# A change to a kernel

A Trainium2 kernel in Tile for eight cores. Each change is traced through the code before it is run; then its result is given, and at the end why.

## The inputs

From the reference program:

~~~python
D_MODEL = 1024
BATCH = 1
SEQ = 1024
DEPTH = 2
N_A_LAYERS = DEPTH // 2
N_B_LAYERS = DEPTH - N_A_LAYERS
MEM_TOKENS = 256
MEM_HEADS = 4
MEM_HEAD_DIM = 64
MEM_WIDTH = MEM_HEADS * MEM_HEAD_DIM
CONV_CH = D_MODEL - MEM_WIDTH
CONV_WIDTH = 31
MIX_WIDTH_A = CONV_CH + MEM_WIDTH
SB_HEADS = 4
SB_HEAD_DIM = 128
SB_WIDTH = SB_HEADS * SB_HEAD_DIM
MIX_WIDTH_B = SB_WIDTH + MEM_WIDTH
Q_BLOCK = 128
N_GROUPS = 4
EXPERTS_PER_GROUP = 4
EXPERT_TOP_K = 2
EXPERT_HIDDEN = D_MODEL // 8
EPS = 1e-6
kernel_name = "yoco_conformer_stickbreak_hmoe"
~~~

The reference program's inputs, by name, type and shape, before any split over the cores:

~~~text
x: bfloat16 [1, 1024, 1024]
mem: bfloat16 [1, 256, 1024]
mem_norm_g: bfloat16 [1024]
mix_norm_g: bfloat16 [2, 1024]
ffn_norm_g: bfloat16 [2, 1024]
w_in_a: bfloat16 [1, 1024, 1792]
conv_w: bfloat16 [1, 31, 768]
conv_ln_g: bfloat16 [1, 768]
conv_ln_b: bfloat16 [1, 768]
w_out_a: bfloat16 [1, 1024, 1024]
w_in_b: bfloat16 [1, 1024, 768]
sb_q_norm_g: bfloat16 [1, 128]
w_out_b: bfloat16 [1, 768, 1024]
kv_norm_g: bfloat16 [1024]
w_kv: bfloat16 [1024, 1024]
sb_k_norm_g: bfloat16 [128]
w_mem_kv: bfloat16 [2, 1024, 512]
mem_q_norm_g: bfloat16 [2, 64]
mem_k_norm_g: bfloat16 [2, 64]
router_g_w: bfloat16 [2, 1024, 4]
router_g_b: bfloat16 [2, 4]
router_e_w: bfloat16 [2, 4, 1024, 4]
router_e_b: bfloat16 [2, 4, 4]
moe_w_in: bfloat16 [2, 4, 4, 1024, 256]
moe_w_down: bfloat16 [2, 4, 4, 128, 1024]
~~~

## The kernel

This version passes the check below.

~~~python
import numpy as np
import ml_dtypes
from concourse import mybir
import concourse.bass as bass
BF = mybir.dt.bfloat16
F32 = mybir.dt.float32
ACT = mybir.ActivationFunctionType
OP = mybir.AluOpType
AX = mybir.AxisListType
G8 = [list(range(8))]
ALL8 = ("core_a", "core_b", "hbm")
EPS = 1e-6
CAP = 32
def input_shard_spec():
    return {
        "x": (None, ALL8, None),
        "conv_w": (None, None, ALL8),
        "moe_w_in": (None, ("core_a", "core_b"), "hbm", None, None),
        "moe_w_down": (None, ("core_a", "core_b"), "hbm", None, None),
    }
def _consts():
    a = np.arange
    t = a(128)
    c = {}
    c["ident"] = np.eye(128)
    c["tl"] = (t[:, None] < t[None, :]).astype(float)
    c["us"] = (t[:, None] > t[None, :]).astype(float)
    c["ones"] = np.ones((128, 128))
    c["sel"] = (t[:, None] // 4 == a(32)[None, :]).astype(float)
    c["pm"] = (t[:, None] % 4 == a(4)[None, :]).astype(float)
    c["cm"] = (t[:, None] % 32 == a(32)[None, :]).astype(float)
    E = np.zeros((128, 4, 36))
    for s in range(4):
        for j in range(31):
            E[j, s, 30 - j + s] = 0.5
    c["E"] = E.reshape(128, 144)
    c["ioc"] = np.broadcast_to(a(32) - 128.0, (128, 32))
    c["dm0"] = (t[:, None] < a(64)[None, :]).astype(float)
    c["dm1"] = (t[:, None] < 64 + a(64)[None, :]).astype(float)
    off, parts, o = {}, [], 0
    for k, v in c.items():
        off[k] = (o, v.shape[1])
        o += v.shape[1]
        parts.append(v)
    return np.concatenate(parts, 1).astype(ml_dtypes.bfloat16), off
def kernel(tc, ins, outs):
    nc = tc.nc
    carr, coff = _consts()
    cdram = nc.inline_tensor(carr, name="kconsts")
    ids = (nc.sync.partition_id(), nc.gpsimd.partition_id())
    most = _model(tc, ins, outs, carr, coff, cdram, ids, 1)
    with tc.If(most > CAP):
        _model(tc, ins, outs, carr, coff, cdram, ids, 128 // CAP)
def _model(tc, ins, outs, carr, coff, cdram, ids, rounds):
    nc = tc.nc
    V, S, T, P, SP = nc.vector, nc.scalar, nc.tensor, nc.gpsimd, nc.sync
    pid, ppid = ids
    with tc.sbuf_pool(name="w", bufs=1) as wp, tc.sbuf_pool(name="a", bufs=1) as ap, \
            tc.sbuf_pool(name="tmp", bufs=2) as tp, tc.psum_pool(name="ps", bufs=4) as pp:
        def bank(dt=F32, shape=None):
            return pp.tile([128, 512] if dt == F32 else [128, 1024], dt, name="bk", tag="bk")
        def acc():
            return pp.tile([128, 512], F32, name="acc", tag="acc")
        def warm(n, lhs=None):
            b = bank()
            lhs = C("ident") if lhs is None else lhs
            for _ in range(n):
                T.matmul(b[0:lhs.shape[1], :], lhsT=lhs, rhs=cst[:, 0:512], start=True, stop=True)
        def small(shape, dt=F32, name="sm", bufs=2, tag=None):
            return tp.tile(shape, dt, name=name, tag=tag or name, bufs=bufs)
        xs = ap.tile([128, 1024], BF, name="xs")
        SP.dma_start(out=xs[:], in_=ins["x"][0])
        cst = wp.tile([128, carr.shape[1]], BF, name="cst")
        SP.dma_start(out=cst[:], in_=cdram[:, :])
        def C(k):
            o, n = coff[k]
            return cst[:, o:o + n]
        memt = ap.tile([128, 2, 1024], BF, name="memt", tag="t4a")
        P.dma_start(out=memt[:], in_=ins["mem"][0].rearrange("(b p) d -> p b d", p=128))
        wa = wp.tile([128, 8, 2, 96], BF, name="wa")
        win = ins["w_in_a"][0].rearrange("(k p) n -> p k n", p=128)
        P.dma_start(out=wa[:, :, 0, :], in_=win[:, :, bass.ds(ppid * 96, 96)])
        P.dma_start(out=wa[:, :, 1, :], in_=win[:, :, bass.ds(ppid * 96 + 768, 96)])
        gr = wp.tile([64, 128], BF, name="gr")
        grow = {"mix0": (0, 8), "mix1": (8, 8), "ffn0": (16, 8), "ffn1": (24, 8), "kv": (32, 8), "memn": (40, 8),
                "clg": (48, 6), "clb": (54, 6), "sbq": (60, 1), "sbk": (61, 1)}
        for n_, (r0, src) in enumerate(((0, ins["mix_norm_g"].rearrange("l (k p) -> (l k) p", p=128)), (40, ins["mem_norm_g"].rearrange("(k p) -> k p", p=128)),
                        (16, ins["ffn_norm_g"].rearrange("l (k p) -> (l k) p", p=128)), (32, ins["kv_norm_g"].rearrange("(k p) -> k p", p=128)),
                        (48, ins["conv_ln_g"][0].rearrange("(k p) -> k p", p=128)), (54, ins["conv_ln_b"][0].rearrange("(k p) -> k p", p=128)),
                        (60, ins["sb_q_norm_g"][0:1, :]), (61, ins["sb_k_norm_g"].rearrange("(k p) -> k p", p=128)))):
            (SP if n_ < 4 else S).dma_start(out=gr[r0:r0 + src.shape[0], :], in_=src)
        eps1 = wp.tile([128, 8], F32, name="mhalf")
        V.memset(eps1[:], -0.5)
        wsm0 = small([128, 8], name="wsm0")
        S.activation(wsm0[:], eps1[:], ACT.Square)
        wb = wp.tile([31, 96], BF, name="wb")
        SP.dma_start(out=wb[:], in_=ins["conv_w"][0])
        wmk = wp.tile([128, 8, 2, 64], BF, name="wmk")
        lsel, hsel = pid // 4, pid % 4
        wmkv = ins["w_mem_kv"].rearrange("l (k p) n -> p (l k) n", p=128)
        for kv in range(2):
            SP.dma_start(out=wmk[:, :, kv, :], in_=wmkv[:, bass.ds(lsel * 8, 8), bass.ds(hsel * 64 + 256 * kv, 64)])
        mg = wp.tile([128, 2, 64], BF, name="mg")
        for i, nm in enumerate(("mem_q_norm_g", "mem_k_norm_g")):
            SP.dma_start(out=mg[:, i, :], in_=ins[nm][bass.ds(lsel, 1), :].to_broadcast([128, 64]))
        wq0 = wp.tile([128, 8, 256], BF, name="wq0", tag="wq")
        SP.dma_start(out=wq0[:], in_=win[:, :, 1536:1792])
        rb = wp.tile([128, 2, 20], BF, name="rb")
        rw = wp.tile([128, 2, 8, 20], BF, name="rw")
        gfr = [wp.tile([128, 1024], BF, name="gfr0", tag="gfr")]
        woa = wp.tile([128, 8, 1024], BF, name="woa", tag="wo")
        wi0 = wp.tile([128, 2, 8, 256], BF, name="wi0")
        wd0 = wp.tile([128, 2, 1024], BF, name="wd0")
        wkv = wp.tile([128, 8, 1024], BF, name="wkv")
        wib = wp.tile([128, 8, 768], BF, name="wib")
        wi, wd = [wi0], [wd0]
        def gated(src, *parts):
            for dst, in_ in parts:
                c_ = dst
                while len(c_.shape) > 2:
                    c_ = c_[:, 0]
                P.tensor_copy(c_[0:1, 0:1], src)
            for dst, in_ in parts:
                SP.dma_start(out=dst, in_=in_)
        def moe_parts(l):
            return [(wi[l][:, e], ins["moe_w_in"][l, 0, e].rearrange("(k p) n -> p k n", p=128)) for e in range(2)] + \
                [(wd[l][:], ins["moe_w_down"][l, 0].rearrange("e p n -> p e n"))]
        def row_parts(w, src, step):
            v = src.rearrange("(k p) n -> p k n", p=128)
            return [(w[:, k:k + step], v[:, k:k + step]) for k in range(0, v.shape[1], step)]
        def collective(out, in_, **kw):
            red = "reduce" in kw
            with tc.collective(replica_groups=G8, shared_outs=[out], shared_ins=[in_] if red else [], sems=1) as cc:
                inc = cc.remote_dma_broadcast_einops(out, in_, remote_sem=cc.sems[0], **kw)
                cc.wait_inc(cc.sems[0], inc, acquire=[out], acquire_for_writing=[in_] if red else [])
        def rsqrt(out, ss, n, width=1):
            t = small([128, width], name="rsq%d" % width)
            V.tensor_scalar(t[:], ss, 1.0 / n, EPS, OP.mult, OP.add)
            P.tensor_tensor(out, t[:], eps1[:, 0:width], OP.pow)
        def row_rstd(x_ap, n):
            junk = small([128, 1024], BF, name="junk", bufs=1)
            ss = small([128, 1], name="ss")
            S.activation(junk[:, 0:n], x_ap, ACT.Square, accum_out=ss[:])
            r_ = small([128, 1], name="rstd")
            rsqrt(r_[:], ss[:], n)
            return r_
        def transpose8(dst, src, gain=None, n=8, eng=None):
            b = bank(BF)
            for k in range(n):
                T.transpose(b[:, 128 * k:128 * k + 128], src[:, 128 * k:128 * k + 128], C("ident"))
            bv = b[:, 0:128 * n].rearrange("p (k t) -> p k t", k=n)
            if gain is None:
                h = n // 2
                V.tensor_copy(dst[:, 0:h], bv[:, 0:h])
                (V.tensor_copy if eng is V else S.copy)(dst[:, h:n], bv[:, h:n])
            else:
                V.tensor_tensor(dst[:], bv, gain.unsqueeze(2).to_broadcast([128, n, 128]), OP.mult)
        front = tc.manual_schedule(engines={mybir.EngineType.PE, mybir.EngineType.Activation, mybir.EngineType.DVE, mybir.EngineType.Pool})
        front.__enter__()
        identf = wp.tile([128, 128], F32, name="identf")
        V.tensor_copy(identf[:], C("ident"))
        def split(src, hi, lo, eng=V):
            S.copy(hi, src)
            eng.tensor_tensor(lo, src, hi, OP.subtract)
        gT = wp.tile([128, 64], F32, name="gT")
        def gain(nm):
            o, n = grow[nm]
            return gT[:, o:o + n]
        hTx = ap.tile([128, 1026], BF, name="hT0")
        hTl = ap.tile([128, 8, 128], BF, name="hTl", tag="da0")
        hTh = hTx[:, 0:1024].rearrange("p (k t) -> p k t", k=8)
        hb_ = bank(BF)
        for k in range(8):
            T.transpose(hb_[:, 128 * k:128 * k + 128], xs[:, 128 * k:128 * k + 128], C("ident"))
        hv = hb_[:].rearrange("p (k t) -> p k t", k=8)
        rx = row_rstd(xs[:], 1024)
        P.tensor_copy(hTx[:, 1024:1025], rx[:])
        P.tensor_tensor(hTx[:, 1025:1026], rx[:], hTx[:, 1024:1025], OP.subtract)
        mT = small([128, 2, 8, 128], BF, name="mT", bufs=1, tag="moexT")
        mms = small([128, 2], name="mms")
        def mem_tr(b):
            b_ = bank(BF)
            for k in range(8):
                T.transpose(b_[:, 128 * k:128 * k + 128], memt[:, b, 128 * k:128 * k + 128], C("ident"))
            for i in range(2):
                (S.copy if b else V.tensor_copy)(mT[:, b, 4 * i:4 * i + 4], b_[:, 512 * i:512 * i + 512].rearrange("p (k t) -> p k t", k=4))
        def mem_sq(b):
            junk = small([128, 1024], BF, name="junk", bufs=1)
            S.activation(junk[:], memt[:, b], ACT.Square, accum_out=mms[:, b:b + 1])
        gb = bank(BF)
        T.transpose(gb[:, 0:62], gr[0:62, :], C("ident")[0:62, 0:62])
        V.tensor_copy(gT[:, 0:62], gb[:, 0:62])
        V.tensor_tensor(hTh[:, 0:4], hv[:, 0:4], gain("mix0")[:, 0:4].unsqueeze(2).to_broadcast([128, 4, 128]), OP.mult)
        for k in range(4, 8):
            S.activation(hTh[:, k], hv[:, k], ACT.Copy, scale=gain("mix0")[:, k:k + 1])
        mem_tr(0)
        mem_sq(0)
        hall = ap.tile([128, 8, 1026], BF, name="hall", tag="big16")
        hl2 = [hall[:, :, 0:512], hall[:, :, 512:1026]]
        with tc.collective(replica_groups=G8, shared_outs=hl2, sems=2) as cc:
            incs = [cc.remote_dma_broadcast_einops(hl2[i], hTx[:, 512 * i:512 + 514 * i], remote_sem=cc.sems[i], repeat="R p f -> S p R f") for i in range(2)]
            for i in range(2):
                cc.wait_inc(cc.sems[i], incs[i], acquire=[hl2[i]])
        mem_tr(1)
        tw = wp.tile([128, 3, 36, 32], BF, name="tw", tag="w8")
        eb = bank()
        wr = small([128, 3, 36], BF, name="wr")
        Ev = C("E").rearrange("p (s j) -> p s j", s=4)
        for g in range(3):
            for s in range(4):
                T.matmul(eb[32 * s:32 * s + 32, 36 * g:36 * g + 36], lhsT=wb[:, 32 * g:32 * g + 32], rhs=Ev[0:31, s, :], start=True, stop=True)
        V.tensor_copy(wr[:], eb[:, 0:108].rearrange("p (g j) -> p g j", g=3))
        def twg(g, eng):
            eng.tensor_tensor(tw[:, g], C("cm").unsqueeze(1).to_broadcast([128, 36, 32]),
                              wr[:, g].unsqueeze(2).to_broadcast([128, 36, 32]), OP.mult)
        twg(0, V)
        twg(2, P)
        warm(5)
        wmh = wp.tile([128, 2, 8, 128], BF, name="wmh", tag="rc0")
        wmv = wmk[:].rearrange("p k a n -> p k (a n)")
        g_ = gain("memn")
        for k in range(8):
            S.activation(wmh[:, 0, k], wmv[:, k], ACT.Copy, scale=g_[:, k:k + 1])
            V.scalar_tensor_tensor(wmh[:, 1, k], wmv[:, k], g_[:, k:k + 1], wmh[:, 0, k], OP.mult, OP.subtract)
        mb = bank()
        for k in range(8):
            for j in range(2):
                for b in range(2):
                    T.matmul(mb[:, 128 * b:128 * b + 128], lhsT=mT[:, b, k, :], rhs=wmh[:, j, k],
                             start=(k + j + b == 0), stop=(k == 7 and j == 1), skip_group_check=True)
        mem_sq(1)
        twg(1, V)
        rm = small([128, 2], name="rm")
        rsqrt(rm[:], mms[:], 1024, 2)
        for k in range(8):
            V.scalar_tensor_tensor(hTl[:, k], hv[:, k], gain("mix0")[:, k:k + 1], hTh[:, k], OP.mult, OP.subtract)
        wag = wa[:].rearrange("p k a n -> p k (a n)")
        pbs = [acc() for _ in range(4)]
        def uproj(s, half):
            pb = pbs[s // 2]
            for k in range(4 * half, 4 * half + 4):
                T.matmul(pb[:, 192 * (s % 2):192 * (s % 2) + 192], lhsT=hall[:, s, 128 * k:128 * k + 128], rhs=wag[:, k, :],
                         start=(k == 0 and s % 2 == 0), stop=(k == 7), skip_group_check=True)
        for s in range(8):
            uproj(s, 0)
        def mem_attn(l, qb, rtok, dst, dlo=None):
            qv = qb.rearrange("p (h d) -> p h d", h=4)
            qs = small([128, 2, 4, 2, 64], BF, name="mqs", bufs=1)
            S.copy(qs[:, 0], qv.unsqueeze(2).to_broadcast([128, 4, 2, 64]))
            V.tensor_tensor(qs[:, 1], qv.unsqueeze(2).to_broadcast([128, 4, 2, 64]), qs[:, 0], OP.subtract)
            sq = small([128, 64], BF, name="msq", bufs=1)
            ss = small([128, 4], name="mqss")
            for h in range(4):
                S.activation(sq[:], qb[:, 64 * h:64 * h + 64], ACT.Square, scale=rtok, accum_out=ss[:, h:h + 1])
            rq = small([128, 4], name="mqr")
            rsqrt(rq[:], ss[:], 64, 4)
            yield
            tb = bank(BF)
            for j in range(2):
                for h in range(4):
                    T.transpose(tb[:, 512 * j + 128 * h:512 * j + 128 * h + 128], qs[:, j, h].rearrange("p a d -> p (a d)"), C("ident"))
            qT = small([128, 2, 4, 128], BF, name="mqT", bufs=1)
            V.tensor_copy(qT[:, 0], tb[:, 0:512].rearrange("p (a t) -> p a t", a=4))
            S.copy(qT[:, 1], tb[:, 512:1024].rearrange("p (a t) -> p a t", a=4))
            V.tensor_scalar(rq[:], rq[:], rtok, None, OP.mult)
            yield
            sb = [bank(), bank()]
            mx = small([128, 4], name="mmx")
            for h in range(4):
                for i in range(2):
                    T.matmul(sb[h // 2][:, 256 * (h % 2):256 * (h % 2) + 256], lhsT=qT[:, i, h, :], rhs=mall[:, 4 * l + h, 0:256],
                             start=(i == 0), stop=(i == 1))
            pe = small([128, 4, 256], BF, name="mpe", bufs=1)
            sm = small([128, 4], name="msum")
            nb = small([128, 4], name="mnb")
            for pr in range(2):
                V.tensor_reduce(mx[:, 2 * pr:2 * pr + 2], sb[pr][:].rearrange("p (h m) -> p h m", h=2), AX.X, OP.max)
                V.scalar_tensor_tensor(nb[:, 2 * pr:2 * pr + 2], mx[:, 2 * pr:2 * pr + 2], -1.0, rq[:, 2 * pr:2 * pr + 2], OP.mult, OP.mult)
                for h in (2 * pr, 2 * pr + 1):
                    S.activation(pe[:, h], sb[pr][:, 256 * (h % 2):256 * (h % 2) + 256], ACT.Exp,
                                 bias=nb[:, h:h + 1], scale=rq[:, h:h + 1], accum_out=sm[:, h:h + 1])
            yield
            rs = small([128, 4], name="mrec")
            V.reciprocal(rs[:], sm[:])
            pn = small([128, 4, 256], BF, name="mpn", bufs=1)
            for h in range(4):
                V.tensor_scalar(pn[:, h], pe[:, h], rs[:, h:h + 1], None, OP.mult)
            yield
            pT = small([128, 8, 128], BF, name="mpT", bufs=1)
            transpose8(pT, pn[:].rearrange("p h m -> p (h m)"), eng=V if l else S)
            yield
            ob = bank()
            for h in range(4):
                sl = slice(64 * (h % 2), 64 * (h % 2) + 64)
                todo = [(b, j) for b in range(2) for j in range(2 - l)]
                for i, (b, j) in enumerate(todo):
                    o = 256 + 128 * b + 64 * j
                    T.matmul(ob[sl, 128 * (h // 2):128 * (h // 2) + 128], lhsT=mall[:, 4 * l + h, o:o + 64], rhs=pT[:, 2 * h + b, :],
                             start=(i == 0), stop=(i == len(todo) - 1))
            ov = ob[:, 0:256].rearrange("p (a t) -> p a t", a=2)
            if dlo is None:
                V.tensor_copy(dst, ov)
            else:
                split(ov, dst, dlo)
            yield
        mixA = ap.tile([128, 10, 128], BF, name="mixA")
        up = ap.tile([128, 3, 264], BF, name="up")
        P.memset(up[:, :, 0:8], 0.0)
        rall = small([128, 8], name="rall")
        V.tensor_tensor(rall[:].unsqueeze(2), hall[:, :, 1024:1025], hall[:, :, 1025:1026], OP.add)
        rh = small([128, 8], name="rhalf")
        V.tensor_scalar(rh[:], rall[:], 0.5, None, OP.mult)
        pmr = small([128, 8, 4], name="pmr", bufs=1)
        V.tensor_tensor(pmr[:], C("pm").unsqueeze(1).to_broadcast([128, 8, 4]), rall[:].unsqueeze(2).to_broadcast([128, 8, 4]), OP.mult)
        mss = small([128, 2], name="mss")
        mjk = small([128, 64], name="mjk")
        for b in range(2):
            S.activation(mjk[:], mb[:, 128 * b:128 * b + 64], ACT.Square, scale=rm[:, b:b + 1], accum_out=mss[:, b:b + 1])
        mgp = small([128, 64], name="mgp")
        V.scalar_tensor_tensor(mgp[:], mg[:, 0], 0.125, mg[:, 1], OP.mult, OP.mult)
        mrs = small([128, 2], name="mrs")
        rsqrt(mrs[:], mss[:], 64, 2)
        clh = wp.tile([128, 12], F32, name="clh")
        o_, _ = grow["clg"]
        V.tensor_scalar(clh[:], gT[:, o_:o_ + 12], 0.5, None, OP.mult)
        sbg = wp.tile([128, 1], F32, name="sbg")
        V.scalar_tensor_tensor(sbg[:], gain("sbq"), float(128 ** -0.5), gain("sbk"), OP.mult, OP.mult)
        mkv = ap.tile([128, 2, 2, 64], BF, name="mkv")
        mpay = ap.tile([128, 512], BF, name="mpay")
        mkf = small([128, 2, 64], name="mkf")
        mvf = small([128, 2, 64], name="mvf")
        ub = [bank(), bank()]
        qab = bank()
        cmks = []
        def m_k0():
            V.tensor_tensor(mrs[:], mrs[:], rm[:], OP.mult)
            for b in range(2):
                V.scalar_tensor_tensor(mkf[:, b], mb[:, 128 * b:128 * b + 64], mrs[:, b:b + 1], mgp[:], OP.mult, OP.mult)
            S.copy(mkv[:, :, 0], mkf[:])
        mpv = mpay[:, 256:512].rearrange("p (b j n) -> p b j n", b=2, j=2)
        def m_v0():
            V.tensor_tensor(mkv[:, :, 1], mkf[:], mkv[:, :, 0], OP.subtract)
            for b in range(2):
                V.tensor_scalar(mvf[:, b], mb[:, 128 * b + 64:128 * b + 128], rm[:, b:b + 1], None, OP.mult)
            S.copy(mpv[:, :, 0], mvf[:])
        def m_v1():
            V.tensor_tensor(mpv[:, :, 1], mvf[:], mpv[:, :, 0], OP.subtract)
        steps = {0: m_k0, 1: m_v0, 2: m_v1}
        def sel(s):
            for g in range(3):
                dst = ub[0][:, 256 * g + 32 * s:256 * g + 32 * s + 32] if g < 2 else ub[1][:, 32 * s:32 * s + 32]
                T.matmul(dst, lhsT=cmks[s][:, g].rearrange("p s c -> p (s c)"), rhs=C("sel"), start=True, stop=True)
        for s in range(8):
            if s % 2 == 0:
                uproj(s, 1)
                uproj(s + 1, 1)
            pb = pbs[s // 2][:, 192 * (s % 2):192 * (s % 2) + 192]
            th = small([128, 96], F32, name="glut", bufs=4)
            S.activation(th[:], pb[:, 96:192], ACT.Tanh, scale=rh[:, s:s + 1])
            cg = small([128, 3, 1, 32], F32, name="gluc", bufs=4)
            V.scalar_tensor_tensor(cg[:].rearrange("p g o c -> p (g o c)"), th[:], 1.0, pb[:, 0:96], OP.add, OP.mult)
            cmk = small([128, 3, 4, 32], BF, name="glum", bufs=4)
            V.tensor_tensor(cmk[:], cg[:].to_broadcast([128, 3, 4, 32]),
                            pmr[:, s:s + 1].unsqueeze(3).to_broadcast([128, 3, 4, 32]), OP.mult)
            cmks.append(cmk)
            for j in range(2):
                T.matmul(qab[:, 0:256], lhsT=(hTl if j else hTh)[:, s, :], rhs=wq0[:, s, :], start=(s == 0 and j == 0), stop=(s == 7 and j == 1))
            if s >= 2:
                sel(s - 2)
            if s in steps:
                steps[s]()
            if s == 3:
                mtb = bank(BF)
                for b in range(2):
                    T.transpose(mtb[:, 128 * b:128 * b + 128], mkv[:, b, 0:2].rearrange("p j n -> p (j n)"), C("ident"))
                V.tensor_copy(mpay[:, 0:256], mtb[:, 0:256])
                mall = ap.tile([128, 8, 512], BF, name="mall", tag="mall")
                collective(mall[:], mpay[:], repeat="R p f -> S p R f")
                SP.dma_start(out=rb[:, :, 0:4], in_=ins["router_g_b"][:, :].unsqueeze(0).to_broadcast([128, 2, 4]))
                for l in range(2):
                    SP.dma_start(out=rb[:, l, 4:20], in_=ins["router_e_b"][l:l + 1].rearrange("o g e -> o (g e)").to_broadcast([128, 16]))
                    if l == 0:
                        SP.dma_start(out=gfr[0][:], in_=ins["ffn_norm_g"][0:1, :].to_broadcast([128, 1024]))
                    SP.dma_start(out=rw[:, l, :, 0:4], in_=ins["router_g_w"][l].rearrange("(k p) n -> p k n", p=128))
                    for g in range(4):
                        SP.dma_start(out=rw[:, l, :, 4 + 4 * g:8 + 4 * g], in_=ins["router_e_w"][l, g].rearrange("(k p) n -> p k n", p=128))
                gated(mall[0:1, 0, 0:1], *row_parts(woa, ins["w_out_a"][0], 4))
        sel(6)
        sel(7)
        S.copy(up[:, 0:2, 8:264], ub[0][:].rearrange("p (g t) -> p g t", g=2))
        V.tensor_copy(up[:, 2, 8:264], ub[1][:, 0:256])
        rwf = wp.tile([128, 2, 8, 20], F32, name="rwf")
        for l in range(2):
            P.tensor_tensor(rwf[:, l], rw[:, l], gain("ffn%d" % l).unsqueeze(2).to_broadcast([128, 8, 20]), OP.mult)
        mem0 = mem_attn(0, qab[:, 0:256], rx[:], mixA[:, 6:8, :], mixA[:, 8:10, :])
        next(mem0)
        cv = ap.tile([128, 2, 4, 96], F32, name="cv", tag="t5")
        for i in range(2):
            cb = bank()
            for g in range(3):
                for m in range(9):
                    T.matmul(cb[:, 128 * g:128 * g + 128], lhsT=up[:, g, bass.ds(8 - m + i, 128, 2)],
                             rhs=tw[:, g, 4 * m:4 * m + 4, :].rearrange("p a c -> p (a c)"), start=(m == 0), stop=(m == 8))
            cbv = cb[:, 0:384].rearrange("p (g a c) -> p a g c", g=3, a=4)
            (S.copy if i else V.tensor_copy)(cv[:, i].rearrange("p a (g c) -> p a g c", g=3), cbv)
            if i == 0:
                next(mem0)
        lnx = ap.tile([128, 8, 96], F32, name="lnx", tag="rca")
        collective(lnx[:], cv[:].rearrange("q i p c -> q (i p) c"), rearrange="R (S t) a c -> S (t a) R c")
        next(mem0)
        gated(lnx[0:1, 0, 0:1], *(moe_parts(0) + row_parts(wkv, ins["w_kv"], 4) + row_parts(wib, ins["w_in_b"][0], 4)))
        lf = lnx[:].rearrange("p r c -> p (r c)")
        st = small([128, 2, 6], name="bst")
        for i in range(2):
            V.bn_stats(st[:, i], lf[:, 384 * i:384 * i + 384])
        mv = small([128, 2], name="bmv")
        V.bn_aggr(mv[:], st[:].rearrange("p a b -> p (a b)"))
        pin = small([128, 2], BF, name="pin")
        V.tensor_copy(pin[:], mv[:])
        warm(4, pin[:])
        lr = small([128, 1], name="lrs")
        rsqrt(lr[:], mv[:, 1:2], 1)
        ln = ap.tile([128, 768], F32, name="ln", tag="da1")
        V.tensor_scalar(ln[:], lf, mv[:, 0:1], lr[:], OP.subtract, OP.mult)
        next(mem0)
        lbs = [bank(), bank()]
        for k in range(6):
            T.transpose(lbs[k // 3][:, 128 * (k % 3):128 * (k % 3) + 128], ln[:, 128 * k:128 * k + 128], identf[:])
        lth = ap.tile([128, 6, 128], F32, name="lth", tag="rc0")
        ly = ap.tile([128, 6, 128], F32, name="ly", tag="rc1")
        V.tensor_tensor(ly[:, 0:3], lbs[0][:, 0:384].rearrange("p (k t) -> p k t", k=3),
                        clh[:, 0:3].unsqueeze(2).to_broadcast([128, 3, 128]), OP.mult)
        V.tensor_tensor(ly[:, 0:3], ly[:, 0:3], clh[:, 6:9].unsqueeze(2).to_broadcast([128, 3, 128]), OP.add)
        for k in range(3, 6):
            S.activation(ly[:, k], lbs[1][:, 128 * (k - 3):128 * (k - 3) + 128], ACT.Identity, scale=clh[:, k:k + 1], bias=clh[:, 6 + k:7 + k])
        for h in range(2):
            sl = slice(3 * h, 3 * h + 3)
            S.activation(lth[:, sl], ly[:, sl], ACT.Tanh)
            V.scalar_tensor_tensor(mixA[:, sl, :], lth[:, sl], 1.0, ly[:, sl], OP.add, OP.mult)
        next(mem0)
        def out_proj(order, w, xin, xout, inps=False, mid=None):
            bs = [acc(), acc()]
            for i in range(2):
                if inps:
                    T.matmul(bs[i][:], lhsT=C("ident"), rhs=xin[:, 512 * i:512 * i + 512], start=True, stop=False)
            for n, (lhs, k) in enumerate(order):
                if n == 3 and mid is not None:
                    next(mid)
                for i in range(2):
                    T.matmul(bs[i][:], lhsT=lhs, rhs=w[:, k, 512 * i:512 * i + 512], start=(n == 0 and not inps), stop=(n == len(order) - 1))
            for i in range(2):
                if inps:
                    (S.copy if i else V.tensor_copy)(xout[:, 512 * i:512 * i + 512], bs[i][:])
                else:
                    V.tensor_tensor(xout[:, 512 * i:512 * i + 512], bs[i][:], xin[:, 512 * i:512 * i + 512], OP.add)
        x1 = ap.tile([128, 1024], F32, name="x1", tag="x1")
        out_proj([(mixA[:, k, :], k if k < 8 else k - 2) for k in (0, 1, 2, 3, 4, 5, 6, 7, 8, 9)], woa, xs, x1, True, mem0)
        front.__exit__(None, None, None)
        wi1 = wp.tile([128, 2, 8, 256], BF, name="wi1", tag="w8")
        wd1 = wp.tile([128, 2, 1024], BF, name="wd1", tag="wq")
        wi.append(wi1)
        wd.append(wd1)
        wob = wp.tile([128, 6, 1024], BF, name="wob", tag="wo")
        cnt = ap.tile([128, 4], F32, name="cnt")
        most = []
        def moe(l, xin, emit):
            xTf = small([128, 8, 128], F32, name="moexT", bufs=1)
            ss = small([128, 2], name="moess")
            for hf in range(2):
                junk = small([128, 1024], BF, name="junk", bufs=1)
                S.activation(junk[:, 0:512], xin[:, 512 * hf:512 * hf + 512], ACT.Square, accum_out=ss[:, hf:hf + 1])
                b = bank()
                for k in range(4):
                    T.transpose(b[:, 128 * k:128 * k + 128], xin[:, 512 * hf + 128 * k:512 * hf + 128 * k + 128], identf[:])
                (S.copy if hf else V.tensor_copy)(xTf[:, 4 * hf:4 * hf + 4], b[:].rearrange("p (k t) -> p k t", k=4))
            st_ = small([128, 1], name="moest")
            V.tensor_scalar(st_[:], ss[:, 0:1], ss[:, 1:2], 1.0 / 1024, OP.add, OP.mult)
            V.tensor_scalar(st_[:], st_[:], EPS, None, OP.add)
            rr = small([128, 1], name="moerr")
            P.tensor_tensor(rr[:], st_[:], eps1[:, 0:1], OP.pow)
            xn = small([128, 1024], BF, name="moexn", bufs=1)
            lgb = bank()
            for k in range(8):
                T.matmul(lgb[:, 0:20], lhsT=xTf[:, k, :], rhs=rwf[:, l, k], start=(k == 0), stop=(k == 7))
            pinr = small([128, 1], BF, name="pinr")
            P.tensor_copy(pinr[:], rr[:])
            warm(4, pinr[:])
            lg = small([128, 20], name="lg")
            V.scalar_tensor_tensor(lg[:], lgb[:, 0:20], rr[:], rb[:, l], OP.mult, OP.add)
            for hf in range(2):
                xr = small([128, 512], F32, name="moexr", bufs=1)
                S.activation(xr[:], xin[:, 512 * hf:512 * hf + 512], ACT.Copy, scale=rr[:])
                P.tensor_tensor(xn[:, 512 * hf:512 * hf + 512], xr[:], gfr[l][:, 512 * hf:512 * hf + 512], OP.mult)
            gm = small([128, 1], name="gmx")
            V.tensor_reduce(gm[:], lg[:, 0:4], AX.X, OP.max)
            goh = small([128, 4], name="goh")
            V.tensor_scalar(goh[:], lg[:, 0:4], gm[:], -1.0, OP.is_ge, OP.add)
            me = small([128, 4, 4], name="mel")
            V.scalar_tensor_tensor(me[:], goh[:].unsqueeze(2).to_broadcast([128, 4, 4]), 1e30,
                                   lg[:, 4:20].rearrange("p (g e) -> p g e", g=4), OP.mult, OP.add)
            mef = me[:].rearrange("p g e -> p (g e)")
            t8 = small([128, 8], name="top8")
            V.max(t8[:], mef)
            m2 = small([128, 16], BF, name="m2")
            V.tensor_scalar(m2[:], mef, t8[:, 1:2], None, OP.is_ge)
            pb = bank()
            T.matmul(pb[:, 0:16], lhsT=C("tl"), rhs=m2[:], start=True, stop=True)
            pos = small([128, 16], BF, name="pos")
            V.scalar_tensor_tensor(pos[:], m2[:], -128.0, pb[:, 0:16], OP.mult, OP.add)
            pv = pos[:].rearrange("p (r e) -> p e r", e=2)
            cb_ = bank()
            T.matmul(cb_[:, 0:16], lhsT=C("ones"), rhs=m2[:], start=True, stop=True)
            V.tensor_reduce(cnt[:, l:l + 1], cb_[:, 0:16], AX.X, OP.max)
            if l:
                V.tensor_reduce(cnt[:, 2:3], cnt[:, 0:2], AX.X, OP.max)
            for rnd in range(rounds):
                if rnd:
                    V.tensor_scalar(pos[:], pos[:], -32.0, None, OP.add)
                sh = small([128, 2, 8, 32], BF, name="shot", bufs=1)
                for e in range(2):
                    V.tensor_tensor(sh[:, e], C("ioc").unsqueeze(1).to_broadcast([128, 8, 32]),
                                    pv[:, e].unsqueeze(2).to_broadcast([128, 8, 32]), OP.is_equal)
                dsf = [ap.tile([128, 8, 256 + e], BF, name="dsp%d" % e, tag="da%d" % e) for e in range(2)]
                rcf = [ap.tile([128, 8, 256 + e], BF, name="rcv%d" % e, tag="rc%d" % e)[:] for e in range(2)]
                dsp, rcv = ([t[:, :, 0:256].rearrange("p r (k s) -> p r k s", k=8) for t in ts] for ts in (dsf, rcf))
                V.tensor_copy(dsf[1][:, :, 256:257], cnt[:, 2 * l:2 * l + 1].unsqueeze(1).to_broadcast([128, 8, 1]))
                with tc.collective(replica_groups=G8, shared_outs=rcf, sems=2) as cc:
                    incs = []
                    for e in range(2):
                        for kk in range(4):
                            db = bank()
                            for j in range(2):
                                k = 2 * kk + j
                                T.matmul(db[:, 256 * j:256 * j + 256], lhsT=xn[:, 128 * k:128 * k + 128], rhs=sh[:, e].rearrange("p r c -> p (r c)"), start=True, stop=True)
                            dv = db[:].rearrange("p (j r s) -> p r j s", j=2, r=8)
                            (S.copy if kk % 2 else V.tensor_copy)(dsp[e][:, :, 2 * kk:2 * kk + 2, :], dv)
                        incs.append(cc.remote_dma_broadcast_einops(rcf[e], dsf[e][:], remote_sem=cc.sems[e], rearrange="R p S f -> S p R f"))
                    warm(3, dsp[0][:, 0, 6, :])
                    for e in range(2):
                        cc.wait_inc(cc.sems[e], incs[e], acquire=[rcf[e]])
                if rnd == 0:
                    ngm = small([128, 2], name="ngm")
                    V.tensor_scalar(ngm[:, 0:1], gm[:], -1.0, None, OP.mult)
                    V.tensor_scalar(ngm[:, 1:2], t8[:, 0:1], -1.0, None, OP.mult)
                    eg = small([128, 4], name="eg")
                    sg = small([128, 2], name="sg")
                    S.activation(eg[:], lg[:, 0:4], ACT.Exp, bias=ngm[:, 0:1], accum_out=sg[:, 0:1])
                    ee = small([128, 16], name="ee")
                    S.activation(ee[:], mef, ACT.Exp, bias=ngm[:, 1:2])
                    em = small([128, 16], name="em")
                    V.tensor_tensor(em[:], ee[:], m2[:], OP.mult)
                    V.tensor_reduce(sg[:, 1:2], em[:], AX.X, OP.add)
                    sp_ = small([128, 1], name="sgp")
                    V.scalar_tensor_tensor(sp_[:], sg[:, 0:1], 2.0, sg[:, 1:2], OP.mult, OP.mult)
                    ri = small([128, 1], name="sgr")
                    V.reciprocal(ri[:], sp_[:])
                    gt = small([128, 16], BF, name="gates")
                    V.tensor_scalar(gt[:], em[:], ri[:], None, OP.mult)
                wc = small([128, 2, 2, 8, 16], BF, name="wcm", bufs=1)
                gv = gt[:].rearrange("p (r e) -> p e r", e=2)
                for e in range(2):
                    for i in range(2):
                        V.tensor_tensor(wc[:, e, i], sh[:, e, :, 16 * i:16 * i + 16], gv[:, e].unsqueeze(2).to_broadcast([128, 8, 16]), OP.mult)
                wcT = small([128, 4, 128], BF, name="wcT", bufs=1)
                transpose8(wcT, wc[:].rearrange("p e i r c -> p (e i r c)"), n=4)
                ysb = [ap.tile([128, 2, 1024], BF, name="ysb%d" % e, tag="da%d" % e) for e in range(2)]
                yrc = ap.tile([128, 2, 2, 1024], BF, name="yrc", tag="mall" if l else "big16")
                if l == 0 and rnd == 0:
                    yv.append(yrc)
                with tc.collective(replica_groups=G8, shared_outs=[yrc[:, 0], yrc[:, 1]], sems=2) as cc:
                    incs = []
                    for e in range(2):
                        hb = [bank(), bank()]
                        for half in range(2):
                            for k in range(8):
                                T.matmul(hb[half][:, 0:256], lhsT=wi[l][:, e, k, 128 * half:128 * half + 128],
                                         rhs=rcv[e][:, :, k, :], start=(k == 0), stop=(k == 7))
                        tha = small([128, 256], BF, name="moeth")
                        S.activation(tha[:], hb[0][:, 0:256], ACT.Tanh, scale=0.5)
                        t1 = small([128, 256], BF, name="moet1")
                        V.scalar_tensor_tensor(t1[:], tha[:], 1.0, hb[0][:, 0:256], OP.add, OP.mult)
                        act = small([128, 2, 8, 16], BF, name="moeact")
                        for i in range(2):
                            V.tensor_tensor(act[:, i], t1[:].rearrange("p (r i c) -> p r i c", r=8, i=2)[:, :, i],
                                            hb[1][:, 0:256].rearrange("p (r i c) -> p r i c", r=8, i=2)[:, :, i], OP.mult)
                        for i in range(2):
                            for hf in range(2):
                                yb = bank()
                                T.matmul(yb[:], lhsT=act[:, i].rearrange("p r c -> p (r c)"), rhs=wd[l][:, e, 512 * hf:512 * hf + 512], start=True, stop=True)
                                (V.tensor_copy if hf else S.copy)(ysb[e][:, i, 512 * hf:512 * hf + 512], yb[:])
                        incs.append(cc.remote_dma_broadcast_einops(yrc[:, e], ysb[e][:], remote_sem=cc.sems[e], rearrange="R (S c) k d -> S (R c) k d"))
                    warm(3, ysb[1][:, 0, 0:32])
                    for e in range(2):
                        cc.wait_inc(cc.sems[e], incs[e], acquire=[yrc[:, e]])
                ob = [acc(), acc()]
                for e in range(2):
                    for hf in range(2):
                        for i in range(2):
                            T.matmul(ob[hf][:], lhsT=wcT[:, 2 * e + i, :], rhs=yrc[:, e, i, 512 * hf:512 * hf + 512], start=(e + i == 0), stop=(e + i == 2))
                if rnd + 1 < rounds:
                    for hf in range(2):
                        V.tensor_tensor(xin[:, 512 * hf:512 * hf + 512], ob[hf][:], xin[:, 512 * hf:512 * hf + 512], OP.add)
            if l and rounds == 1:
                seen = ap.tile([128, 1], mybir.dt.int32, name="seen")
                V.tensor_reduce(seen[:], rcf[1][:, :, 256:257].rearrange("p r o -> p (r o)"), AX.X, OP.max)
                most.append(nc.values_load(seen[0:1, 0:1], min_val=0, max_val=128))
            emit(ob)
        x2 = ap.tile([128, 1024], F32, name="x2", tag="t4a")
        yv = []
        def emit0(ob):
            for hf in range(2):
                V.tensor_tensor(x2[:, 512 * hf:512 * hf + 512], ob[hf][:], x1[:, 512 * hf:512 * hf + 512], OP.add)
        moe(0, x1, emit0)
        gfr.append(wp.tile([128, 1024], BF, name="gfr1", tag="gfr"))
        SP.dma_start(out=gfr[1][:], in_=ins["ffn_norm_g"][1:2, :].to_broadcast([128, 1024]))
        gated(yv[0][0:1, 1, 0, 0:1], *(moe_parts(1) + row_parts(wob, ins["w_out_b"][0], 3)))
        backb = tc.manual_schedule(engines={mybir.EngineType.PE, mybir.EngineType.Activation, mybir.EngineType.DVE})
        backb.__enter__()
        lb16 = ap.tile([128, 3, 8, 128], BF, name="lb16", tag="big16")
        sT, h2T, h2l = lb16[:, 0], lb16[:, 1], lb16[:, 2]
        tb2 = [bank(), bank()]
        for k in range(8):
            T.transpose(tb2[k // 4][:, 128 * (k % 4):128 * (k % 4) + 128], x2[:, 128 * k:128 * k + 128], identf[:])
        for hf in range(2):
            ho = 1 - hf
            for k in range(4 * ho, 4 * ho + 4):
                S.activation(sT[:, k], tb2[ho][:, 128 * (k % 4):128 * (k % 4) + 128], ACT.Copy, scale=gain("kv")[:, k:k + 1])
            V.tensor_tensor(h2T[:, 4 * hf:4 * hf + 4], tb2[hf][:].rearrange("p (k t) -> p k t", k=4),
                            gain("mix1")[:, 4 * hf:4 * hf + 4].unsqueeze(2).to_broadcast([128, 4, 128]), OP.mult)
            for k in range(4 * hf, 4 * hf + 4):
                V.scalar_tensor_tensor(h2l[:, k], tb2[hf][:, 128 * (k % 4):128 * (k % 4) + 128], gain("mix1")[:, k:k + 1], h2T[:, k], OP.mult, OP.subtract)
        r2 = row_rstd(x2[:], 1024)
        kb, qb, vb, mqb = acc(), acc(), acc(), acc()
        for k in range(8):
            for j in range(2):
                T.matmul(mqb[:, 0:256], lhsT=lb16[:, 1 + j, k, :], rhs=wib[:, k, 512:768], start=(k == 0 and j == 0), stop=(k == 7 and j == 1))
        snd = ap.tile([128, 2560], BF, name="snd", tag="t5")
        s_kq = snd[:, 0:1536].rearrange("p (h s f) -> p h s f", h=4, s=2)
        s_v = snd[:, 1536:2560].rearrange("p (h s f) -> p h s f", h=4, s=2)
        rca = ap.tile([128, 2560], BF, name="rca", tag="rca")
        r_kq = rca[:, 0:1536].rearrange("p (r f) -> p r f", r=8)
        r_v = rca[:, 1536:2560].rearrange("p (r f) -> p r f", r=8)
        def head_norm(b_, nm):
            sq = small([128, 128], BF, name="hsq", bufs=1)
            ss = small([128, 4], name="hss")
            for h in range(4):
                S.activation(sq[:], b_[:, 128 * h:128 * h + 128], ACT.Square, scale=r2[:], accum_out=ss[:, h:h + 1])
            rq = small([128, 4], name="hrs")
            rsqrt(rq[:], ss[:], 128, 4)
            yield
            V.tensor_scalar(rq[:], rq[:], r2[:], None, OP.mult)
            o = small([128, 4, 128], BF, name=nm, bufs=1)
            V.tensor_tensor(o[:], b_[:].rearrange("p (h d) -> p h d", h=4), rq[:].unsqueeze(2).to_broadcast([128, 4, 128]), OP.mult)
            yield
            tb_ = bank(BF)
            for h in range(4):
                T.transpose(tb_[:, 128 * h:128 * h + 128], o[:, h], C("ident"))
            yield tb_[:, 0:512].rearrange("p (h t) -> p h t", h=4)
        mixB = ap.tile([128, 2, 128], BF, name="mixB")
        with tc.collective(replica_groups=G8, shared_outs=[r_kq, r_v], sems=2) as cc:
            mem1 = mem_attn(1, mqb[:, 0:256], r2[:], mixB[:])
            next(mem1)
            for k in range(8):
                T.matmul(qb[:], lhsT=h2T[:, k, :], rhs=wib[:, k, 0:512], start=(k == 0), stop=(k == 7))
            qn = head_norm(qb, "qhat")
            next(qn)
            for k in range(8):
                T.matmul(kb[:], lhsT=sT[:, k, :], rhs=wkv[:, k, 0:512], start=(k == 0), stop=(k == 7))
            next(mem1)
            kn = head_norm(kb, "khat")
            next(kn)
            next(qn)
            qt = next(qn)
            for s in range(2):
                V.tensor_scalar(s_kq[:, :, s, 128:192], qt[:, :, 64 * s:64 * s + 64], sbg[:], None, OP.mult)
            next(mem1)
            for k in range(8):
                T.matmul(vb[:], lhsT=sT[:, k, :], rhs=wkv[:, k, 512:1024], start=(k == 0), stop=(k == 7))
            next(kn)
            kt = next(kn)
            for s in range(2):
                V.tensor_copy(s_kq[:, :, s, 0:128], kt)
            inc0 = cc.remote_dma_broadcast_einops(r_kq, s_kq.rearrange("p h s f -> p (h s) f"), remote_sem=cc.sems[0], rearrange="R p S f -> S p R f")
            for s in range(2):
                S.activation(s_v[:, :, s, :], vb[:].rearrange("p (h d) -> p h d", h=4), ACT.Copy, scale=r2[:])
            inc1 = cc.remote_dma_broadcast_einops(r_v, s_v.rearrange("p h s f -> p (h s) f"), remote_sem=cc.sems[1], rearrange="R p S f -> S p R f")
            warm(3)
            cc.wait_inc(cc.sems[0], inc0, acquire=[r_kq])
            cc.wait_inc(cc.sems[1], inc1, acquire=[r_v])
        next(mem1)
        next(mem1)
        wsm = small([128, 1], name="wsm")
        S.activation(wsm[:], s_v[:, 0, 1, 0:1], ACT.Softplus)
        next(mem1)
        dmk = wp.tile([128, 64], BF, name="dmk")
        o0, _ = coff["dm0"]
        SP.dma_start(out=dmk[:], in_=cdram[:, bass.ds((pid % 2) * 64 + o0, 64)])
        place = {0: (0, 0), 1: (1, 0), 2: (2, 0), 3: (3, 0), 5: (3, 320), 4: (4, 0), 6: (4, 256), 7: (4, 384)}
        wid = {0: 512, 1: 448, 2: 384, 3: 512, 4: 448}
        sp = ap.tile([128, 5, 512], BF, name="spl", tag="t5")
        uw = ap.tile([128, 2, 5, 512], BF, name="unwt", tag="big16")
        un, wt = uw[:, 0], uw[:, 1]
        for bkx in (4, 3, 2, 1, 0):
            zb = bank()
            mem = [b for b in range(8) if place[b][0] == bkx]
            for b in mem:
                o = place[b][1]
                n = 64 * (8 - b)
                T.matmul(zb[:, o:o + n], lhsT=r_kq[:, b, 0:128], rhs=r_kq[:, b:8, 128:192], start=True, stop=True)
            S.activation(sp[:, bkx, 0:wid[bkx]], zb[:, 0:wid[bkx]], ACT.Softplus)
            S.activation(un[:, bkx, 0:wid[bkx]], zb[:, 0:wid[bkx]], ACT.Softplus, scale=-1.0)
            for b in mem:
                o = place[b][1]
                V.tensor_tensor(sp[:, bkx, o:o + 64], sp[:, bkx, o:o + 64], dmk[:], OP.mult)
        atb = acc()
        for n_, bkx in enumerate((4, 3, 2, 1, 0)):
            rvb = bank()
            mem = [b for b in range(8) if place[b][0] == bkx]
            for b in mem:
                o = place[b][1]
                n = 64 * (8 - b)
                T.matmul(rvb[:, o:o + n], lhsT=C("ident"), rhs=un[:, bkx, o:o + n], start=True, stop=False)
                for b2 in range(7, b, -1):
                    x_, y_ = place[b2]
                    n2 = 64 * (8 - b2)
                    T.matmul(rvb[:, o + n - n2:o + n], lhsT=C("ones"), rhs=sp[:, x_, y_:y_ + n2], start=False, stop=False)
                T.matmul(rvb[:, o:o + n], lhsT=C("us"), rhs=sp[:, bkx, o:o + n], start=False, stop=True)
            S.activation(wt[:, bkx, 0:wid[bkx]], rvb[:, 0:wid[bkx]], ACT.Exp, scale=-1.0)
            for b in mem:
                o = place[b][1]
                V.tensor_tensor(wt[:, bkx, o:o + 64], wt[:, bkx, o:o + 64], dmk[:], OP.mult)
        order = [b for bkx in (4, 3, 2, 1, 0) for b in range(8) if place[b][0] == bkx]
        for i_, b in enumerate(order):
            x_, y_ = place[b]
            n = 64 * (8 - b)
            T.matmul(atb[:, 512 - n:512], lhsT=r_v[:, b, :], rhs=wt[:, x_, y_:y_ + n], start=(i_ == 0), stop=(i_ == 7), skip_group_check=True)
        backb.__exit__(None, None, None)
        ao = ap.tile([128, 8, 64], BF, name="ao")
        V.tensor_copy(ao[:], atb[:].rearrange("p (r t) -> p r t", r=8))
        art = ap.tile([128, 8, 64], BF, name="art")
        collective(art[:], ao[:], rearrange="R p S f -> S p R f")
        x3 = ap.tile([128, 1024], F32, name="x3", tag="x1")
        out_proj([(mixB[:, k, :], 4 + k) for k in range(2)] + [(art[:, 2 * k:2 * k + 2, :].rearrange("p a t -> p (a t)"), k) for k in range(4)], wob, x2, x3)
        xo = ap.tile([128, 2, 512], BF, name="xo")
        xfb = ap.tile([128, 2, 8, 512], BF, name="xfb", tag="big16")
        o3 = outs[0][0].rearrange("(r p) d -> p r d", p=128)
        def emit1(ob):
            with tc.collective(replica_groups=G8, shared_outs=[xfb[:, 0], xfb[:, 1]], sems=2) as cc:
                incs = []
                for hf in range(2):
                    V.tensor_tensor(xo[:, hf], ob[hf][:], x3[:, 512 * hf:512 * hf + 512], OP.add)
                    incs.append(cc.remote_dma_broadcast_einops(xfb[:, hf], xo[:, hf], remote_sem=cc.sems[hf], repeat="R p f -> S p R f"))
                for hf in range(2):
                    cc.wait_inc(cc.sems[hf], incs[hf], acquire=[xfb[:, hf]])
            for hf in range(2):
                SP.dma_start(out=o3[:, :, 512 * hf:512 * hf + 512], in_=xfb[:, hf])
        moe(1, x3, emit1)
        return most[0] if most else None
~~~

## The check

Each version is built for the chip and then run in the instruction-level simulator with its race detector on. The run must end, and the outputs must be finite and agree with the reference within bounds. A version can fail by a data race, a semaphore race, a deadlock, NaN or inf, wrong values, a read of memory that it has not written, or a refusal by the build. The simulator fills memory that was never written with NaN and refuses most reads of bytes that still belong to an earlier tile. Tile gives a tile its slot at its first write; tiles of one tag take their slots in the order in which the code first writes them, while other ready work may be reordered; a deadlock over slots is found when the kernel is built. The race detector takes semaphore waits and drains, with what follows from them, as order. Queue order serves between TensorE's matmuls and transposes, except in the row-tile case below; on another engine it does not order a compute instruction's write after an earlier compute instruction's read, whatever the distance. It also counts as data races, when nothing orders them, two engines on one PSUM bank and 32-partition quadrant, reads included; two matmuls from different row tiles of one tiling mode into one bank and quadrant; and two Pool instructions in which different Q7 cores both read or both write the same 16 partitions, the cores being counted from each operand's start partition. A wait on an engine's compute instruction covers its earlier compute instructions. Most reads of SBUF or PSUM bytes last written under another tensor's name are refused, padding included.

## Change 1, to the kernel above

~~~diff
--- before.py
+++ after.py
@@ -2,6 +2,7 @@
 import ml_dtypes
 from concourse import mybir
 import concourse.bass as bass
+from concourse.replica_groups import get_cc_xor_peer_info
 BF = mybir.dt.bfloat16
 F32 = mybir.dt.float32
 ACT = mybir.ActivationFunctionType
@@ -745,14 +746,25 @@
         xfb = ap.tile([128, 2, 8, 512], BF, name="xfb", tag="big16")
         o3 = outs[0][0].rearrange("(r p) d -> p r d", p=128)
         def emit1(ob):
-            with tc.collective(replica_groups=G8, shared_outs=[xfb[:, 0], xfb[:, 1]], sems=2) as cc:
-                incs = []
+            left = ap.tile([128, 1], F32, name="left")
+            with tc.collective(replica_groups=G8, shared_outs=[xfb[:, 0], xfb[:, 1], left[:]], sems=3) as cc:
                 for hf in range(2):
                     V.tensor_tensor(xo[:, hf], ob[hf][:], x3[:, 512 * hf:512 * hf + 512], OP.add)
-                    incs.append(cc.remote_dma_broadcast_einops(xfb[:, hf], xo[:, hf], remote_sem=cc.sems[hf], repeat="R p f -> S p R f"))
-                for hf in range(2):
-                    cc.wait_inc(cc.sems[hf], incs[hf], acquire=[xfb[:, hf]])
+                for arm in tc.SwitchCoreId([mybir.EngineType.Pool], n=128):
+                    r = arm.logical % 8
+                    to0 = [get_cc_xor_peer_info(arm.logical - r + q, q, node_id_4=arm.node_id_4) for q in range(8)]
+                    if r:
+                        for hf in range(2):
+                            cc.remote_dma(xfb[:, hf, r], xo[:, hf], remote_sem=cc.sems[hf], pid=to0[r].peer_pid,
+                                          routing_id=to0[r].peer_routing_id, dma_engine_mask=to0[r].peer_dma_mask)
+                    else:
+                        cc.wait_entry_barrier(synchronizes=[xfb[:, 0], xfb[:, 1]])
+                        for hf in range(2):
+                            cc.wait_inc(cc.sems[hf], sum(t.peer_dma_mask.bit_count() for t in to0[1:]), acquire=[xfb[:, hf]])
+                n_in = cc.remote_sem_update_broadcast(cc.sems[2], replica_group_size=8, release=[xfb[:, 0], xfb[:, 1]]).ins.remote_sem_inc()
+                cc.wait_inc(cc.sems[2], n_in, acquire=[left[:]])
             for hf in range(2):
-                SP.dma_start(out=o3[:, :, 512 * hf:512 * hf + 512], in_=xfb[:, hf])
+                SP.dma_start(out=o3[:, 0, 512 * hf:512 * hf + 512], in_=xo[:, hf])
+                SP.dma_start(out=o3[:, 1:8, 512 * hf:512 * hf + 512], in_=xfb[:, hf, 1:8])
         moe(1, x3, emit1)
         return most[0] if most else None
~~~

### Trace

1. The hunks, in order.
 - Import: the name `get_cc_xor_peer_info` is added; it is build-time Python.
 - `emit1` head: a new tile `left`, [128,1] F32 in pool `a` under its own tag, is added. The collective's shared outs become `xfb[:, 0]`, `xfb[:, 1]` and `left[:]`, and `sems` goes from 2 to 3.
 - Loop over `hf`: the add into `xo[:, hf]` stays; the two broadcasts into `xfb[:, hf]` go, and so does the `wait_inc` pair that every core ran.
 - A Pool switch on core id: arms with r != 0 send `xo[:, hf]` to `xfb[:, hf, r]` at a peer; the arm with r == 0 waits on an entry barrier and on `cc.sems[0]` and `cc.sems[1]`.
 - Tail of the collective: a semaphore update to all eight on `cc.sems[2]`, and a wait on it that acquires `left`.
 - Output: per half, one DMA of `xo[:, hf]` to `o3[:, 0]` and one of `xfb[:, hf, 1:8]` to `o3[:, 1:8]`.

2. Space. `left` adds 4 bytes of data per partition, before padding. `xo` and `xfb` keep their shapes: 2*512*2 = 2,048 bytes and 2*8*512*2 = 16,384 bytes. Growth is small, so no total is formed.

3. Who is the peer? `to0` is built from `get_cc_xor_peer_info(arm.logical - r + q, q, ...)` for q = 0..7. For an arm with r = 1, `to0[1]` is taken for core base+1 with xor 1, which names base+0. For r = 5 it is core base+5 with xor 5, again base+0. For r = 7 it is base+7 xor 7 = base+0. Every sender therefore targets core 0 of the group. The helper's body is left out; its name and arguments support this reading.

4. What lands where? Core 1 sends `xo[:, 0]` and `xo[:, 1]`, each [128,512] BF, to `xfb[:, 0, 1]` and `xfb[:, 1, 1]` on core 0. Core 5 sends to index 5 there and core 7 to index 7. Shapes match: `xfb[:, hf, r]` is [128,512]. On core 0, indices 1 to 7 of both halves are filled, and index 0 is not. No arm sends to any core but 0, so on cores 1 to 7 no statement of this collective writes any byte of `xfb`.

5. Do core 0's counts close? It waits for the sum of `peer_dma_mask.bit_count()` over `to0[1:]`, that is, over seven senders, on each of `cc.sems[0]` and `cc.sems[1]`. Each sender issues one DMA per half with the mask from its own `to0[r]`, and the halves use separate semaphores, so no increment of one half can fill the other's wait. How many increments `remote_dma` posts per mask bit is left out of the printed lines; one per engine is what the wait assumes, and the Trainium skill's DMA page describes a per-engine completion count.

6. Can the semaphore tail hang? Each core sends one update on `cc.sems[2]` to the group and waits for `n_in`. Core 0 sends its update after its data waits in the Pool stream; cores 1 to 7 send theirs after issuing their DMAs. Core 0's data waits depend only on the seven senders, and the senders' DMAs depend on core 0 only for entry. No cycle is visible. Whether `remote_dma` itself takes an entry wait for core 0's old use of the `big16` bytes lies in builder code that is left out.

7. Is the send ordered after `xo` is written? The `V.tensor_tensor` to `xo[:, hf]` is traced before the switch, and the remote DMA reads `xo[:, hf]`. Tile tracks that read after write, and the same holds for the later local DMA from `xo`. The add reads PSUM `ob[hf]` and SBUF `x3`, which is one PSUM input, and VectorE may do that. `xo` is SBUF BF, a legal DMA source. These close.

8. `left` is acquired and never read by any instruction. No read of unwritten bytes arises from it.

9. The output on core 0: `o3[:, 0]` takes core 0's own `xo[:, hf]`, which is block 0. `o3[:, 1:8]` takes `xfb[:, hf, 1:8]`, shape [128,7,512] on both sides, all written by the seven senders and acquired by the waits in the r == 0 arm. On core 0 the output is complete and right.

10. Do those output DMAs run only on core 0? The loop `for hf in range(2): SP.dma_start(...)` stands outside `with tc.collective` and outside `for arm in tc.SwitchCoreId(...)`. No `tc.If` on the core id surrounds it. Every core runs all four DMAs. Take core 3: it reads `xfb[:, 0, 1:8]`, byte offsets 1,024 to 8,191 of the tile in each partition, then `xfb[:, 1, 1:8]`, offsets 9,216 to 16,383.

11. Who wrote those bytes on core 3 under the name `xfb`? By step 4, nobody. `xfb` carries `tag="big16"` in pool `a` with bufs=1, so its slot was earlier `hall` (8*1026*2 = 16,416 bytes), then `yrc` of layer 0 (2*2*1024*2 = 8,192 bytes), then `lb16` (3*8*128*2 = 6,144 bytes), then `uw` (2*5*512*2 = 10,240 bytes). Offsets 1,024 to 8,191 lie inside `uw`, which was written in part as `sp`'s companions `un` and `wt`; the rest was last written under an older name. Offsets 10,240 and up were last written as `hall`. All of them are bytes of earlier tiles.

12. Does the acquire make them valid? The semaphore wait on `cc.sems[2]` orders core 3 after core 0's release, but moves no data. Neither `release=[xfb[:, 0], xfb[:, 1]]` nor listing `xfb` in `shared_outs` writes a byte on core 3. In the earlier version the broadcast with `repeat="R p f -> S p R f"` filled all eight indices on every core, which is what the removed lines did. The check refuses most reads of SBUF or PSUM bytes last written under another tensor's name, so the second output DMA on cores 1 to 7 is refused.

13. Even past that refusal, core 3 would write its own block to `o3[:, 0]` and stale bytes to the other seven blocks. Which cores' outputs are compared is left out, so this stays a secondary fault.

14. Weighing. The read of `xfb[:, hf, 1:8]` on cores 1 to 7 is certain on every schedule, because it depends on no timing and needs no branch: the first `_model` call already reaches `emit1`. The wrong blocks would show only at the later comparison. The builder's handling of `wait_entry_barrier` in one arm and of the per-mask counts is unseen, and gives no printed fault. The forecast is a refused read of another tile's bytes.

Verdict before the run: it reads memory that it has not written, or goes out of bounds (chance of passing: 6 in 100).

### Result

The version read memory that it had not written, or went out of bounds.

~~~text
concourse.bass_interp.WorkerFailure: Worker process crashed during simulation: 2 (exit code 1), 3 (exit code 1), 4 (exit code 1), 5 (exit code 1), 6 (exit code 1), 7 (exit code 1), 8 (exit code 1)
Worker 2 raised RuntimeError: Attempt to read data for sbuf tensor xfb_1371 (id: 195) accessed memory that's potentially conflicting with
- yrc_914 (line 568, id: 148)
- lb16_1025 (line 620, id: 156)
- unwt_1242 (line 702, 
~~~

## Trying a fix

Steps 10 to 12 found this fault. The message's worker 2 reads `xfb_1371`, whose `big16` bytes still belong to `yrc_914`, `lb16_1025` and `unwt_1242`; workers 2 to 8 likely are cores 1 to 7. The list is cut there. The output DMAs must run only where the gather arrives.

~~~diff
--- before.py
+++ after.py
@@ -762,9 +762,8 @@
                         for hf in range(2):
                             cc.wait_inc(cc.sems[hf], sum(t.peer_dma_mask.bit_count() for t in to0[1:]), acquire=[xfb[:, hf]])
+                            P.dma_start(out=o3[:, 0, 512 * hf:512 * hf + 512], in_=xo[:, hf])
+                            P.dma_start(out=o3[:, 1:8, 512 * hf:512 * hf + 512], in_=xfb[:, hf, 1:8])
                 n_in = cc.remote_sem_update_broadcast(cc.sems[2], replica_group_size=8, release=[xfb[:, 0], xfb[:, 1]]).ins.remote_sem_inc()
                 cc.wait_inc(cc.sems[2], n_in, acquire=[left[:]])
-            for hf in range(2):
-                SP.dma_start(out=o3[:, 0, 512 * hf:512 * hf + 512], in_=xo[:, hf])
-                SP.dma_start(out=o3[:, 1:8, 512 * hf:512 * hf + 512], in_=xfb[:, hf, 1:8])
         moe(1, x3, emit1)
         return most[0] if most else None
~~~

Only the arm with `r == 0` now reads `xfb`, and a dependent in that arm waits for that arm's count, so cores 1 to 7 touch no stale byte. The DMAs sit on Pool, the one engine that the switch names. Space and counts stay. The new risks are an output left unwritten on cores 1 to 7, should the check compare it, and builder rules for a local DMA inside such an arm. The first weighs more. Chance of passing: 66 in 100.

The patched version passed the check.

The run confirms that with both output DMAs in the `r == 0` arm the gather passes, and that the check accepts a kernel whose seven other cores write no output. It was not run on a chip.

The patch cures the fault and keeps the gather on one core. It gives up running those DMAs outside the collective: the update on `cc.sems[2]`, which releases `xfb`, now follows them in the code.

## Why change 1 failed

The rule is the check's own: most reads of SBUF or PSUM bytes last written under another tensor's name are refused. Before the change `repeat="R p f -> S p R f"` filled all eight blocks on every core, so an output DMA on each core was safe.

The wait on `cc.sems[2]` could not replace that. It holds later accesses of `left`, of which there are none, and the end of the kernel, but not the output DMAs.

On a chip, not run, the seven cores of the failing version would copy stale SBUF bytes to their `outs[0]`.

The trace in hindsight. The forecast was right; steps 10 to 12 decided it.

Step 5 rests the increment count on left-out lines, and step 3 likewise rests on the helper's unseen body. The later pass supports both.

Step 6 is false in "after its data waits in the Pool stream": the default `wait_inc` executes nothing and holds no engine. Core 0's update waits through `release=` at most, so the no-hang conclusion survives, and the patched version keeps those lines. Step 12 is false in "orders core 3 after core 0's release": that wait holds later accesses of `left`, not those of `xfb` and `xo`, so the output DMAs, which touch `xfb` and `xo`, do not wait for it. Its point that no data moves stands.

Step 13's second fault, other cores writing their own block to `o3[:, 0]`, is absent from the patched version, where only r == 0 writes output.

To carry over. When an all-to-all push is narrowed to one receiving core, check that every later read of the receive buffer is confined to that core, or to bytes that the reading core has had written in that buffer by other means; a semaphore wait on the others does not put data in their tile.
